# A change to a kernel

A Trainium2 kernel in Tile. Each change is traced through the code before it is run; then its result is given, and at the end why.

## The inputs

From the reference program:

~~~python
D_MODEL = 1024
BATCH = 1
SEQ = 512
DEPTH = 1
HEAD_DIM = 64
D_MIX = D_MODEL
D_MIX_A = D_MIX // 2
D_MIX_B = D_MIX - D_MIX_A
N_HEADS_A = D_MIX_A // HEAD_DIM
DIFF_QK_DIM = HEAD_DIM // 2
N_HEADS_B = D_MIX_B // HEAD_DIM
GQA_GROUP = 4
N_KV_B = N_HEADS_B // GQA_GROUP
D_FF = ((8 * D_MODEL // 3 + 127) // 128) * 128
GRID_W = 64
ROPE_THETA = 10000.0
ROPE_AXIS_DIM = HEAD_DIM // 2
N_BUCKETS = 32
MAX_DISTANCE = 128
Q_BLOCK = 128
EPS = 1e-6
COLS_QA = N_HEADS_A * 2 * DIFF_QK_DIM
COLS_KA = N_HEADS_A * 2 * DIFF_QK_DIM
COLS_VA = N_HEADS_A * HEAD_DIM
COLS_QB = N_HEADS_B * HEAD_DIM
COLS_KB = N_KV_B * HEAD_DIM
COLS_VB = N_KV_B * HEAD_DIM
D_IN_PROJ = COLS_QA + COLS_KA + COLS_VA + COLS_QB + COLS_KB + COLS_VB
kernel_name = "hybrid_diffattn_gqa_axialrope_macaron"
_first_inputs = setup_inputs
_narrow_inputs = setup_inputs
~~~

The reference program's inputs, by name, type and shape:

~~~text
x: float32 [1, 512, 1024]
ffn1_norm: float32 [1, 1024]
ffn1_w_gate: float32 [1, 1024, 2816]
ffn1_w_up: float32 [1, 1024, 2816]
ffn1_w_down: float32 [1, 2816, 1024]
mix_norm: float32 [1, 1024]
w_in: float32 [1, 1024, 2304]
lambda_q1: float32 [1, 32]
lambda_k1: float32 [1, 32]
lambda_q2: float32 [1, 32]
lambda_k2: float32 [1, 32]
diff_subln: float32 [1, 64]
q_norm: float32 [1, 64]
k_norm: float32 [1, 64]
rel_bias: float32 [32, 8]
w_out: float32 [1, 1024, 1024]
ffn2_norm: float32 [1, 1024]
ffn2_w_gate: float32 [1, 1024, 2816]
ffn2_w_up: float32 [1, 1024, 2816]
ffn2_w_down: float32 [1, 2816, 1024]
final_norm: float32 [1024]
~~~

## The kernel

This version passes the check below.

~~~python
from contextlib import ExitStack
import numpy as np
import concourse.bacc as bacc
import concourse.bass as bass
import concourse.tile as tile
from concourse import mybir
from concourse.bass_utils import run_bass_kernel_spmd
from concourse.masks import make_identity
F32 = mybir.dt.float32
F32R = mybir.dt.float32r
AF = mybir.ActivationFunctionType
ALU = mybir.AluOpType
AX = mybir.AxisListType
P = 128
S = 512
D = 1024
DFF = 2816
NK = D // P
NF = DFF // P
NT = S // P
EPS = 1e-6
BIG = 3.0e38
WARM = 10
KEEP = 3
JOIN = "VDD"
FILL_ORDER = ("qk1", "qk2", "va1", "qk3", "kv", "qb0", "qb1")
BANKS = {"A": 2, "B": 3, "C": 1, "D": 2}
O_TAGS = ("D", "DDBB")
AHEAD = 200
AHEAD_OF_A = 16.0
FILLS = (2.75, 2.75, 2.75, 2.75, 1.0, 1.0, 1.0, 1.0, 2.0)
LAG_T = 3
LAG_V = 4
NJ = NF // 2
NXG = 14
NAMES = [
    "x", "ffn1_norm", "ffn1_w_gate", "ffn1_w_up", "ffn1_w_down", "mix_norm", "w_in",
    "lambda_q1", "lambda_k1", "lambda_q2", "lambda_k2", "diff_subln", "q_norm", "k_norm",
    "rel_bias", "w_out", "ffn2_norm", "ffn2_w_gate", "ffn2_w_up", "ffn2_w_down", "final_norm",
]
def bucket_onehot():
    rel = np.arange(-511, 513)
    n = np.abs(rel)
    nf = np.maximum(n, 1).astype(np.float32)
    large = 8 + (np.log(nf / np.float32(8)) / np.float32(np.log(16.0)) * np.float32(8)).astype(np.int32)
    large = np.minimum(large, 15)
    b = np.where(rel > 0, 16, 0) + np.where(n < 8, n, large)
    return -(np.arange(32)[:, None] == b[None, :]).astype(np.float32)
def rope_tables():
    pos = np.arange(S)
    inv = np.float32(10000.0) ** (-np.arange(0, 32, 2, dtype=np.float32) / np.float32(32))
    row = (pos // 64).astype(np.float32)
    col = (pos % 64).astype(np.float32)
    ang = np.concatenate([row[:, None] * inv[None], col[:, None] * inv[None]], axis=-1)
    c = np.repeat(np.cos(ang), 2, axis=1)
    s = np.repeat(np.sin(ang), 2, axis=1)
    s[:, 0::2] *= np.float32(-1)
    return np.stack([c, s], axis=1).astype(np.float32)
class Blocks:
    def __init__(self, tc, pool, specs, ahead):
        self.tc, self.nc, self.pool, self.specs, self.ahead = tc, tc.nc, pool, specs, ahead
        self.raw, self.split = {}, {}
        self.nload = self.nsplit = 0
        self.fpool = None
    def load(self, upto):
        while self.nload < min(upto, len(self.specs)):
            i = self.nload
            name, kind, shape, parts = self.specs[i]
            t = self.pool.tile([P] + shape, F32, tag="raw", name=f"raw_{name}", bufs=2)
            for dst, src in parts:
                self.nc.sync.dma_start(out=t[dst], in_=src)
            self.raw[i] = t
            self.nload += 1
    def pair(self, shape, name):
        return [self.pool.tile([P] + shape, F32R, tag=w, name=f"{w}_{name}", bufs=2) for w in ("hi", "lo")]
    def parts(self, hi, lo, src):
        self.nc.scalar.copy(out=hi, in_=src)
        self.nc.vector.tensor_sub(lo, src, hi.bitcast(F32))
    def convert(self, upto):
        while self.nsplit < min(upto, len(self.specs)):
            i = self.nsplit
            self.load(i + 1)
            name, kind, shape, _ = self.specs[i]
            if kind == "gate_up" and self.fpool is None:
                return
            t = self.raw.pop(i)
            self.split[i] = getattr(self, kind)(t, shape, name)
            self.nsplit += 1
    def plain(self, t, shape, name):
        hi, lo = self.pair(shape, name)
        step = (shape[0] + 1) // 2
        for a in range(0, shape[0], step):
            b = min(shape[0], a + step)
            self.parts(hi[:, a:b, :], lo[:, a:b, :], t[:, a:b, :])
        return hi, lo
    def gate_up(self, t, shape, name):
        b11, b12, b21, b22 = t[:, 0:4, 0:P], t[:, 0:4, P:], t[:, 4:8, 0:P], t[:, 4:8, P:]
        hi, lo = self.pair(shape, name)
        T = {}
        for n, x, y in ((3, b22, b12), (1, b12, b11), (2, b22, b12), (4, b21, None)):
            if n != 1:
                T[n] = self.fpool.tile([P, 4, P], F32, tag="T", name=f"T{n}_{name}", bufs=3)
            eng = self.nc.gpsimd if n in (3, 2) else self.nc.vector
            eng.tensor_sub(b12 if n == 1 else T[n], x, T[2] if n == 4 else y)
        out = {1: (hi[:, 0:4, 0:P], lo[:, 0:4, 0:P]), 5: (hi[:, 0:4, P:], lo[:, 0:4, P:]),
               2: (hi[:, 4:8, 0:P], lo[:, 4:8, 0:P]), 3: (hi[:, 4:8, P:], lo[:, 4:8, P:])}
        self.parts(hi[:, 4:8, :], lo[:, 4:8, :], t[:, 4:8, :])
        self.parts(hi[:, 0:4, :], lo[:, 0:4, :], t[:, 0:4, :])
        for p, n in ((7, 3), (6, 2), (4, 4)):
            h, l = (self.fpool.tile([P, 4, P], F32R, tag=f"t{w}", name=f"t{w}{n}_{name}", bufs=4) for w in "hl")
            self.parts(h, l, T[n])
            out[p] = h, l
        return out
    def get(self, i, further=True):
        if not further:
            self.convert(i + 1)
            self.load(i + 2)
            return self.split.pop(i)
        with self.tc.high_priority(self.ahead):
            self.convert(i + 1)
            self.load(i + 2)
            self.convert(i + 2)
            self.load(i + 3)
        return self.split.pop(i)
def build(ctx, tc, a, out):
    nc = tc.nc
    PS = bass.MemoryType.PSUM
    x = a["x"][0]
    rows = lambda w, n: w.rearrange("(k p) c -> p k c", p=P)
    w_in = a["w_in"][0].rearrange("(k p) c -> p k c", p=P)
    w_out = a["w_out"][0].rearrange("(k p) c -> p k c", p=P)
    ffn = []
    for i in (1, 2):
        ffn.append([a[f"ffn{i}_w_{n}"][0].rearrange("(k p) c -> p k c", p=P) for n in ("gate", "up", "down")])
    const = ctx.enter_context(tc.tile_pool(name="const", bufs=1))
    keep = ctx.enter_context(tc.tile_pool(name="keep", bufs=1))
    wpool = ctx.enter_context(tc.tile_pool(name="wpool", bufs=2))
    xgpool = ctx.enter_context(tc.tile_pool(name="xgpool", bufs=1))
    psum = ctx.enter_context(tc.tile_pool(name="psum", bufs=1, space=PS))
    dram = ctx.enter_context(tc.tile_pool(name="dram", bufs=1, space=bass.MemoryType.DRAM))
    def bank(tag, name):
        return psum.tile([P, 512], F32, tag=tag, name=name, bufs=BANKS[tag])
    specs, at = [], {}
    def add(key, name, kind, shape, parts):
        at[key] = len(specs)
        specs.append((name, kind, shape, parts))
    full = slice(None)
    for i in (0, 1):
        g, u, d = ffn[i]
        for j in range(NJ):
            for m, w in (("g", g), ("u", u)):
                cs = slice(256 * j, 256 * j + 256)
                if (i, j) == (0, 0):
                    parts = [((full, slice(0, 4)), w[:, 0:4, cs]), ((full, slice(4, 8)), w[:, 4:8, cs])]
                else:
                    parts = [(full, w[:, :, cs])]
                add((m, i, j), f"{m}{i}{j}", "gate_up" if j else "plain", [NK, 256], parts)
        for j in range(NJ):
            add(("d", i, j), f"d{i}{j}", "plain", [2, D], [(full, d[:, 2 * j:2 * j + 2, :])])
        if i == 0:
            cols = {"va0": 1024, "va1": 1280, "kv": 2048, "qb0": 1536, "qb1": 1792}
            for nm in ("va0", "qk0") + FILL_ORDER:
                if nm in cols:
                    parts = [(full, w_in[:, :, cols[nm]:cols[nm] + 256])]
                else:
                    c = P * int(nm[2])
                    parts = [((full, full, slice(0, P)), w_in[:, :, c:c + P]),
                             ((full, full, slice(P, 2 * P)), w_in[:, :, 512 + c:512 + c + P])]
                add(nm, nm, "plain", [NK, 256], parts)
            for part in (0, 1):
                for h in (0, 1):
                    add(("o", part, h), f"o{part}{h}", "plain", [4, 512],
                        [(full, w_out[:, 4 * part:4 * part + 4, 512 * h:512 * h + 512])])
    blocks = Blocks(tc, wpool, specs, AHEAD)
    ordered = []
    def matmul(*args, **kw):
        i = nc.tensor.matmul(*args, **kw)
        if ordered:
            tc.keep_in_program_order(i)
    def transpose(*args):
        i = nc.tensor.transpose(*args)
        if ordered:
            tc.keep_in_program_order(i)
    def mm3(ps, lh, ll, rh, rl, start, stop):
        matmul(ps, lh, rh, start=start, stop=False)
        matmul(ps, lh, rl, start=False, stop=False)
        matmul(ps, ll, rh, start=False, stop=stop)
    ident = const.tile([P, P], F32, name="ident")
    make_identity(nc, ident)
    mhalf = const.tile([P, 16], F32, name="mhalf")
    nc.vector.memset(mhalf, -0.5)
    ffn_cm = tc.tile_pool(name="ffn1", bufs=1, reuse_waits="tile")
    fpool = blocks.fpool = ffn_cm.__enter__()
    warm = fpool.tile([P, S], F32R, tag="T", name="warm", bufs=3)
    nc.vector.memset(warm.bitcast(F32), 0.0)
    pw = bank("A", "warm_ps")
    for i in range(WARM):
        nc.tensor.matmul(pw, warm[:, :P], warm, start=True, stop=True)
    xv = x.rearrange("(t p) c -> p t c", p=P)
    xn = [keep.tile([P, D], F32, name=f"xn{t}") for t in range(NT)]
    def gain_rows(src):
        g = fpool.tile([P, D], F32, tag="ut", name="G", bufs=1)
        nc.sync.dma_start(out=g, in_=src.partition_broadcast(P))
        return g
    nc.sync.dma_start(out=xn[0], in_=xv[:, 0, :])
    nc.sync.dma_start(out=xn[1], in_=xv[:, 1, :])
    blocks.load(1)
    gcol = {}
    for nm in ("ffn1", "mix", "ffn2"):
        gcol[nm] = const.tile([P, NK], F32, name=f"gcol_{nm}")
        nc.sync.dma_start(out=gcol[nm], in_=a[f"{nm}_norm"][0].rearrange("(k p) -> p k", p=P))
        if nm == "ffn1":
            for t in (2, 3):
                nc.sync.dma_start(out=xn[t], in_=xv[:, t, :])
            blocks.load(2)
    def rsqrt(ss, tag):
        r = const.tile([P, 1], F32, tag="r", name=f"r_{tag}", bufs=4)
        total = ss
        if ss.shape[-1] == 2:
            nc.vector.tensor_add(r, ss[:, 0:1], ss[:, 1:2])
            total = r
        nc.vector.tensor_scalar(out=r, in0=total, scalar1=1.0 / D, scalar2=EPS, op0=ALU.mult, op1=ALU.add)
        last["pool"] = nc.gpsimd.tensor_tensor(out=r, in0=r, in1=mhalf[:, 0:1], op=ALU.pow).ins
        return r
    last = {}
    def after_last():
        stack_ = ExitStack()
        for e in ("act", "dve", "pool"):
            stack_.enter_context(tc.issue_after(last[e]))
        return stack_
    def root(t, tag, parts=2):
        z = fpool.tile([P, D], F32, tag="g1", name=f"z_{tag}{t}", bufs=2)
        ss = const.tile([P, 2], F32, tag="ss", name=f"ss_{tag}{t}", bufs=4)
        for h in range(parts):
            c = slice(D // parts * h, D // parts * (h + 1))
            nc.scalar.activation(z[:, c], xn[t][:, c], AF.Square, accum_out=ss[:, h:h + 1])
        return rsqrt(ss[:, :parts], f"{tag}{t}"), z
    def half_T(half, tags, tag, between=None, parts=2):
        ps = [bank(tags[kp], f"xt_{tag}{half}{kp}") for kp in range(4)]
        for i in range(2):
            t = 2 * half + i
            r, z = root(t, tag, parts)
            nc.vector.tensor_scalar_mul(z, xn[t], r)
            for k in range(NK):
                c = 256 * (k % 2) + P * i
                nc.tensor.transpose(ps[k // 2][:, c:c + P], z[:, P * k:P * k + P], ident)
            if between:
                between()
        return [(p.rearrange("p (k s) -> p k s", k=2)[:, e, :]) for p in ps for e in range(2)]
    def gained(hl, e, p, gain):
        last["act"] = nc.scalar.activation(hl[0][:, e, :], p, AF.Copy, scale=gain).ins
        last["dve"] = nc.vector.scalar_tensor_tensor(out=hl[1][:, e, :], in0=p, scalar=gain,
                                              in1=hl[0][:, e, :].bitcast(F32), op0=ALU.mult, op1=ALU.subtract).ins
    def pair_of(name):
        return [xgpool.tile([P, 4, 256], F32R, tag="xg", name=f"{name}{w}", bufs=NXG) for w in "hl"]
    def left_first(g, tag, between=None, parts=2):
        ps = half_T(0, "DDBB", tag, between, parts)
        L, raw = {}, {}
        for n in ("A11", "A12"):
            L[n] = pair_of(f"{n}{tag}")
            raw[n] = fpool.tile([P, 4, 256], F32, tag="H", name=f"{n}r{tag}", bufs=NJ)
        for k in range(NK):
            gained(L["A11" if k < 4 else "A12"], k % 4, ps[k], g[:, k:k + 1])
        for k in range(NK):
            nc.scalar.activation(raw["A11" if k < 4 else "A12"][:, k % 4, :], ps[k], AF.Copy, scale=g[:, k:k + 1])
        return L, raw
    def left_second(L, raw, g, tag, parts):
        ps = half_T(1, "BCDD", tag, None, parts)
        L["A21"] = [fpool.tile([P, 4, 256], F32R, tag="H", name=f"A21{w}{tag}", bufs=NJ) for w in "hl"]
        L["A22"] = pair_of(f"A22{tag}")
        for n in ("A21", "S1"):
            raw[n] = fpool.tile([P, 4, 256], F32, tag="H", name=f"{n}r{tag}", bufs=NJ)
        for k in range(NK):
            gained(L["A21" if k < 4 else "A22"], k % 4, ps[k], g[:, k:k + 1])
        for k in range(4):
            last["act"] = nc.scalar.activation(raw["A21"][:, k, :], ps[k], AF.Copy, scale=g[:, k:k + 1]).ins
            last["dve"] = nc.vector.scalar_tensor_tensor(
                out=raw["S1"][:, k, :], in0=ps[4 + k], scalar=g[:, 4 + k:5 + k],
                in1=raw["A21"][:, k, :], op0=ALU.mult, op1=ALU.add).ins
    def left_sums(L, raw, tag):
        for n, x_, y_ in (("S2", "S1", "A11"), ("S1", None, None), ("S3", "A11", "A21"), ("S4", "A12", "S2")):
            if x_:
                raw[n] = fpool.tile([P, 4, 256], F32, tag="H", name=f"{n}r{tag}", bufs=NJ)
                nc.vector.tensor_sub(raw[n], raw[x_], raw[y_])
            L[n] = pair_of(f"{n}{tag}")
            nc.scalar.copy(out=L[n][0], in_=raw[n])
            nc.vector.tensor_sub(L[n][1], raw[n], L[n][0].bitcast(F32))
    OPERAND = {1: "A11", 2: "A12", 3: "S4", 4: "A22", 5: "S1", 6: "S2", 7: "S3"}
    def gate_up(i, L, raw, second, other):
        H = []
        n = 0
        for j in range(NJ):
            Hj = fpool.tile([P, 4, 256], F32, tag="H", name=f"H{i}_{j}", bufs=NJ)
            g1 = fpool.tile([P, 4, 256], F32, tag="g1", name=f"g1_{i}_{j}", bufs=2)
            if j == 0:
                first_blocks(i, L, raw, Hj, g1, second)
            else:
                if other:
                    other(j)
                for m in "gu":
                    one_block(i, j, m, L, Hj, g1, n)
                    n += 1
            H.append(Hj)
        return H
    def first_blocks(i, L, raw, Hj, g1, second):
        ps = {(m, c): bank("A" if m == "g" else "B", f"{m}{i}_0{c}") for m in "gu" for c in range(2)}
        w = {}
        def products(m, r_):
            wh, wl = w[m]
            for c in range(2):
                o = ps[m, c][:, 256 * r_:256 * r_ + 256]
                cs = slice(P * c, P * c + P)
                for k in range(NK):
                    xh, xl = L[f"A{r_ + 1}{k // 4 + 1}"]
                    mm3(o, wh[:, k, cs], wl[:, k, cs], xh[:, k % 4, :], xl[:, k % 4, :],
                        start=k == 0, stop=k == NK - 1)
        w["g"] = blocks.get(at["g", i, 0], further=False)
        products("g", 0)
        with after_last():
            w["u"] = blocks.get(at["u", i, 0], further=False)
        second()
        products("u", 0)
        with after_last():
            left_sums(L, raw, f"f{i + 1}")
            blocks.convert(at["g", i, 1] + 1)
        for m in "gu":
            products(m, 1)
        for c in range(2):
            o = lambda m: ps[m, c].rearrange("p (r s) -> p r s", r=2)
            nc.scalar.activation(g1[:, c::2, :], o("g"), AF.Silu)
            nc.vector.scalar_tensor_tensor(out=Hj[:, c::2, :], in0=o("u"), scalar=0.5, in1=g1[:, c::2, :],
                                           op0=ALU.mult, op1=ALU.mult)
    def one_block(i, j, m, L, Hj, g1, n):
        w = blocks.get(at[(m, i, j)])
        nm = f"{m}{i}_{j}"
        acc = {}
        def product(p, c, half=0):
            if c not in acc:
                acc[c] = bank({"a": "A", "b": "B", "c": "CB"[n % 2], "d": "D"}[c], f"{c}{nm}")
            ps = acc[c][:, 256 * half:256 * half + 256]
            wh, wl = w[p]
            xh, xl = L[OPERAND[p]]
            for k in range(4):
                mm3(ps, wh[:, k, :], wl[:, k, :], xh[:, k, :], xl[:, k, :], start=k == 0, stop=k == 3)
            return acc[c].rearrange("p (u s) -> p u s", u=2)
        product(1, "a")
        p1 = fpool.tile([P, 1, 256], F32, tag="tmp", name=f"p1{nm}", bufs=2)
        nc.scalar.copy(out=p1[:, 0, :], in_=acc["a"][:, 0:256])
        product(2, "b")
        b_ = product(6, "b", 1)
        dst = g1 if m == "g" else fpool.tile([P, 4, 256], F32, tag="ut", name=f"ut{nm}", bufs=1)
        nc.vector.tensor_add(dst[:, 0::3, :], b_, p1.to_broadcast([P, 2, 256]))
        product(5, "c")
        c_ = product(7, "c", 1)
        nc.vector.tensor_add(dst[:, 1:3, :], c_, dst[:, 3:4, :].to_broadcast([P, 2, 256]))
        nc.vector.tensor_add(dst[:, 3, :], c_[:, 0, :], dst[:, 2, :])
        product(3, "d")
        d_ = product(4, "d", 1)
        nc.vector.tensor_add(dst[:, 1:3, :], d_, dst[:, 1:3, :])
        if m == "g":
            nc.scalar.activation(g1, g1, AF.Silu)
        else:
            nc.vector.scalar_tensor_tensor(out=Hj, in0=dst, scalar=0.5, in1=g1, op0=ALU.mult, op1=ALU.mult)
    LAST = 1
    def down(i, H, done):
        acc = {}
        for t, tags in ((2, "DD"), (3, "BB"), (0, "AA"), (1, "CB")):
            for h in range(2):
                acc[t, h] = bank(tags[h], f"dn{i}{t}{h}")
        ready = {}
        def left(j):
            if j < NJ and j not in ready:
                with tc.high_priority(AHEAD):
                    hl = pair_of(f"h{i}{j}")
                    nc.scalar.copy(out=hl[0], in_=H[j])
                    nc.vector.tensor_sub(hl[1], H[j], hl[0].bitcast(F32))
                    ready[j] = hl
        def products(js, w, t, halves=(0, 1)):
            for j in js:
                for c in range(2):
                    s = 2 * (t // 2) + c
                    hh, hl = (x_[:, s, P * (t % 2):P * (t % 2) + P] for x_ in ready[j])
                    for h in halves:
                        cs = slice(512 * h, 512 * h + 512)
                        mm3(acc[t, h], hh, hl, w[j][0][:, c, cs], w[j][1][:, c, cs],
                            start=j == 0 and c == 0, stop=j == NJ - 1 and c == 1)
        w = {}
        for j in range(NJ):
            left(j)
            w[j] = blocks.get(at["d", i, j])
            left(j + 1)
            if j < NJ - LAST:
                for t in range(NT):
                    products([j], w, t)
        for t in (2, 3, 0, 1):
            for h in range(2):
                products(range(NJ - LAST, NJ), w, t, (h,))
                cs = slice(512 * h, 512 * h + 512)
                nc.vector.tensor_add(xn[t][:, cs], acc[t, h], xn[t][:, cs])
            done(t)
    def temp(shape, name):
        return fpool.tile(shape, F32, tag="H", name=name, bufs=NJ)
    def temp_r(shape, name):
        return fpool.tile(shape, F32R, tag="H", name=name, bufs=NJ)
    toep = []
    tabs = {}
    subln = const.tile([P, 1], F32, name="subln")
    nlam = const.tile([P, 1], F32, name="nlam")
    def small_things(j):
        if j == 1:
            bias_inputs()
        if j == 3:
            bias_rows()
            other_tables()
    oh = []
    def bias_inputs():
        for j in range(2):
            nc.sync.dma_start(out=subln[64 * j:64 * j + 64, :], in_=a["diff_subln"].rearrange("o k -> k o"))
        nc.vector.tensor_scalar_mul(subln, subln, 0.8)
        relb = const.tile([32, 8], F32, name="relb")
        nc.sync.dma_start(out=relb, in_=a["rel_bias"])
        rbh = const.tile([32, 8], F32R, name="rbh")
        rbl = const.tile([32, 8], F32R, name="rbl")
        nc.vector.tensor_copy(rbh, relb)
        nc.vector.tensor_sub(rbl, relb, rbh.bitcast(F32))
        oh.append((rbh, rbl))
        for h in range(2):
            onehot = temp([32, 512], f"onehot{h}")
            nc.sync.dma_start(out=onehot, in_=a["c_onehot"][:, 512 * h:512 * h + 512])
            oh_r = temp_r([32, 512], f"onehot_r{h}")
            nc.vector.tensor_copy(oh_r, onehot)
            oh.append(oh_r)
    def bias_rows():
        nbd = dram.tile([8, D], F32, name="nbd")
        rbh, rbl = oh[0]
        for h in range(2):
            pb = bank("B", f"pb{h}")
            nc.tensor.matmul(pb[:8, :], rbh, oh[1 + h], start=True, stop=False)
            nc.tensor.matmul(pb[:8, :], rbl, oh[1 + h], start=False, stop=True)
            nb = temp([8, 512], f"nb{h}")
            nc.vector.tensor_copy(nb, pb[:8, :])
            nc.sync.dma_start(out=nbd[:, 512 * h:512 * h + 512], in_=nb)
        for h in range(8):
            td = dram.tile([P, D], F32, name=f"toep{h}")
            nc.sync.dma_start(out=td, in_=nbd[h, :].partition_broadcast(P))
            toep.append(td)
    def other_tables():
        lam4 = temp([P, 4, 32], "lam4")
        for i, nm in enumerate(("lambda_q1", "lambda_k1", "lambda_q2", "lambda_k2")):
            nc.sync.dma_start(out=lam4[:, i, :], in_=a[nm][0].partition_broadcast(P))
        lsum = const.tile([P, 2], F32, name="lsum")
        ltmp = temp([P, 2, 32], "ltmp")
        nc.vector.tensor_mul(ltmp, lam4[:, 0::2, :], lam4[:, 1::2, :])
        nc.vector.reduce_sum(lsum, ltmp, axis=AX.X)
        nc.scalar.activation(lsum, lsum, AF.Exp)
        nc.vector.tensor_sub(nlam, lsum[:, 1:2], lsum[:, 0:1])
        nc.vector.tensor_scalar_add(nlam, nlam, -0.2)
        rope = temp([P, NT, 2, 64], "rope")
        nc.sync.dma_start(out=rope, in_=a["c_rope"].rearrange("(t p) s d -> p t s d", p=P))
        for nm, scale in (("q", 0.125), ("k", 1.0)):
            gb = temp([P, 64], f"gb_{nm}")
            nc.sync.dma_start(out=gb, in_=a[f"{nm}_norm"][0].partition_broadcast(P))
            cg = const.tile([P, NT, 64], F32, name=f"cg_{nm}")
            sg = const.tile([P, NT, 64], F32, name=f"sg_{nm}")
            if scale != 1.0:
                nc.vector.tensor_scalar_mul(gb, gb, scale)
            nc.vector.tensor_mul(cg, rope[:, :, 0, :], gb[:, None, :].to_broadcast([P, NT, 64]))
            for e in range(2):
                nc.vector.tensor_mul(sg[:, :, e::2], rope[:, :, 1, e::2],
                                     gb[:, None, 1 - e::2].to_broadcast([P, NT, 32]))
            tabs[nm] = (cg, sg)
    def first_half(g, tag, between=None, parts=2):
        L, raw = left_first(g, tag, between, parts)
        return L, raw, lambda: left_second(L, raw, g, tag, parts)
    def keep_warm():
        for _ in range(KEEP):
            nc.tensor.matmul(pw, warm[:, :P], warm, start=True, stop=True)
    L, raw, second = first_half(gcol["ffn1"], "f1", keep_warm, 1)
    H = gate_up(0, L, raw, second, small_things)
    xg = []
    def mix_half(half):
        if not xg:
            for k in range(NK):
                t = xgpool.tile([P, 2, S], F32R, tag="xg", name=f"xm{k}", bufs=NXG)
                xg.append((t[:, 0, :], t[:, 1, :]))
        s = slice(256 * half, 256 * half + 256)
        for k, p in enumerate(half_T(half, "DDBB", "mx")):
            gained([x_[:, None, s] for x_ in xg[k]], 0, p, gcol["mix"][:, k:k + 1])
    down(0, H, lambda t: mix_half(t // 2) if t % 2 else None)
    blocks.fpool = None
    ffn_cm.__exit__(None, None, None)
    ap_cm = tc.tile_pool(name="attn", bufs=1)
    ap_ = ap_cm.__enter__()
    st = {}
    def proj_qk(pair):
        nm = f"qk{pair}"
        whi, wlo = blocks.get(at[nm])
        res = []
        for h in range(2):
            ps = bank("D", f"p{nm}{h}")
            cs = slice(P * h, P * h + P)
            for k in range(NK):
                mm3(ps, whi[:, k, cs], wlo[:, k, cs], *xg[k], start=k == 0, stop=k == NK - 1)
                yield 1.0
            hi, lo = (ap_.tile([P, S], F32R, tag="hl", name=f"{nm}{h}{w}", bufs=8) for w in "hl")
            if h == 1:
                nc.scalar.copy(out=hi, in_=ps)
                nc.vector.tensor_sub(lo, ps, hi.bitcast(F32))
            else:
                scale = -(32.0 ** -0.5)
                nc.scalar.activation(hi, ps, AF.Copy, scale=scale)
                nc.vector.scalar_tensor_tensor(out=lo, in0=ps, scalar=scale, in1=hi.bitcast(F32),
                                               op0=ALU.mult, op1=ALU.subtract)
            res.append((hi, lo))
        qk.append(stacks(*res, nm))
    def stack(nm, hl, order, j):
        t = pa.tile([P, S], F32R, tag="st", name=f"st_{nm}{j}", bufs=8)
        for g in range(len(order)):
            nc.sync.dma_start(out=t[32 * g:32 * g + 32, :].bitcast(F32),
                              in_=hl[order[g]][32 * j:32 * j + 32, :].bitcast(F32))
        return t
    def proj_N(nm, evac, tag="D"):
        whi, wlo = blocks.get(at[nm])
        for t2 in (1, 0):
            ps = bank(tag, f"p{nm}{t2}")
            for i in range(2):
                t = 2 * t2 + i
                o = ps[:, 256 * i:256 * i + 256]
                ts_ = slice(P * t, P * t + P)
                for k in range(NK):
                    mm3(o, xg[k][0][:, ts_], xg[k][1][:, ts_], whi[:, k, :], wlo[:, k, :],
                        start=k == 0, stop=k == NK - 1)
                    yield 0.5
            for i in range(2):
                evac(ps[:, 256 * i:256 * i + 256], 2 * t2 + i)
        st[nm] = True
    pa_cm = tc.tile_pool(name="attnA", bufs=1, reuse_waits="tile")
    pa = pa_cm.__enter__()
    va = pa.tile([P, NT, 512], F32, name="va")
    vst = xgpool.tile([P, NT, 2, P], F32R, tag="xg", name="vst", bufs=NXG)
    OT = [None] * 8
    def ev_va(c0):
        def ev(ps, t):
            nc.scalar.copy(out=va[:, t, c0:c0 + 256], in_=ps)
        return ev
    def rms_rope(ps, t, n, tab, name):
        cg, sg = tab
        y = ap_.tile([P, n, 64], F32, tag="rp", name=f"ry_{name}", bufs=4)
        nc.scalar.copy(out=y.rearrange("p n d -> p (n d)"), in_=ps)
        sq = ap_.tile([P, n, 64], F32, tag="rp", name=f"rq_{name}", bufs=4)
        nc.scalar.activation(sq.rearrange("p n d -> p (n d)"), ps, AF.Square)
        f = ap_.tile([P, n], F32, tag="rf", name=f"rf_{name}", bufs=2)
        nc.vector.reduce_sum(f, sq, axis=AX.X)
        nc.vector.tensor_scalar(out=f, in0=f, scalar1=1.0 / 64, scalar2=EPS,
                                op0=ALU.mult, op1=ALU.add)
        nc.gpsimd.tensor_tensor(out=f, in0=f, in1=mhalf[:, :n], op=ALU.pow)
        for e in range(2):
            nc.gpsimd.tensor_mul(sq[:, :, e::2], y[:, :, 1 - e::2],
                                 sg[:, t, None, e::2].to_broadcast([P, n, 32]))
        nc.vector.tensor_mul(y, y, cg[:, t, None, :].to_broadcast([P, n, 64]))
        nc.vector.tensor_add(y, y, sq)
        return y, f
    qn = {}
    k2 = []
    def ev_kv(ps, t):
        v = ps[:, 128:256].rearrange("p (g d) -> p g d", g=2)
        nc.scalar.copy(out=vst[:, t, :, 0:64], in_=v)
        nc.vector.tensor_sub(vst[:, t, :, 64:128], v, vst[:, t, :, 0:64].bitcast(F32))
        y, f = rms_rope(ps[:, :128], t, 2, tabs["k"], f"k{t}")
        d = ap_.tile([P, 2, 64], F32, tag="qn", name=f"kn{t}", bufs=4)
        nc.vector.tensor_mul(d, y, f[:, :, None].to_broadcast([P, 2, 64]))
        qn["k", t] = d
    def ev_qb(c):
        def ev(ps, t):
            y, f = rms_rope(ps, t, 4, tabs["q"], f"q{c}{t}")
            d = ap_.tile([P, 4, 64], F32, tag="qn", name=f"qn{c}{t}", bufs=4)
            nc.vector.tensor_mul(d, y, f[:, :, None].to_broadcast([P, 4, 64]))
            qn[c, t] = d
        return ev
    def head_T(key, h, name):
        pt = bank("B", f"hT_{name}")
        for t in range(NT):
            transpose(pt[:64, P * t:P * t + P], qn[key, t][:, h, :], ident)
        return pt[:64, :]
    def make_k2():
        both = xgpool.tile([P, 2, S], F32R, tag="xg", name="k2", bufs=NXG)
        for g in range(2):
            pt = head_T("k", g, f"k{g}")
            t = both[:, g, :]
            nc.scalar.copy(out=t[0:64, :], in_=pt)
            nc.vector.tensor_sub(t[64:128, :], pt, t[0:64, :].bitcast(F32))
            k2.append(t)
    def pv(ps, pt_sb, v):
        for j in range(NT):
            matmul(ps, pt_sb[:, P * j:P * j + P], v(j), start=j == 0, stop=j == NT - 1)
    def transposed(pm, name):
        pt = bank("B", f"pt_{name}")
        for j in range(NT):
            transpose(pt[:, P * j:P * j + P], pm[:, P * j:P * j + P], ident)
        sb = pa.tile([P, S], F32, tag="PT", name=f"PT_{name}", bufs=2)
        nc.scalar.copy(out=sb, in_=pt)
        return sb
    def finish_O(o, c, pool, scale, tag):
        pt = bank("B", f"ot_{c}")
        for t in range(NT):
            transpose(pt[:, P * t:P * t + P], o[:, t, :], ident)
        both = pool.tile([P, 2, S], F32R, tag=tag, name=f"ot{c}", bufs=NXG)
        hi, lo = both[:, 0, :], both[:, 1, :]
        nc.scalar.activation(hi, pt, AF.Copy, scale=scale)
        nc.vector.scalar_tensor_tensor(out=lo, in0=pt, scalar=scale, in1=hi.bitcast(F32),
                                       op0=ALU.mult, op1=ALU.subtract)
        OT[c] = (hi, lo)
    def A_scores(u):
        pair, h, qt = u["pair"], u["h"], u["qt"]
        head, n = 2 * pair + h, u["name"]
        if qt == 0:
            T = pa.tile([P, 896], F32, tag="T", name=f"T{head}", bufs=2)
            td = toep[head]
            nc.sync.dma_start(out=T, in_=bass.AP(tensor=td.tensor, offset=td.offset + 127, ap=[[D - 1, P], [1, 896]]))
            st["T", head] = T
            if h == 0:
                st["l", u["kind"], pair] = ap_.tile([P, NT, 2], F32, tag="l1", name=f"l1_{pair}", bufs=2)
        T, l1 = st["T", head], st["l", u["kind"], pair]
        q4, k4 = qk[pair]
        m = ap_.tile([P, 2], F32, tag="m", name=f"m_{n}", bufs=4)
        l2 = ap_.tile([P, 1], F32, tag="l2", name=f"l2_{n}", bufs=4)
        u["p"], u["l2"] = [], l2
        for s in range(2):
            ps = bank("A", f"s{n}{s}")
            matmul(ps, q4[h, s][:96, P * qt:P * qt + P], k4[h, s][:96, :], start=True, stop=True)
            sc = ap_.tile([P, S], F32, tag="s", name=f"s_{n}{s}", bufs=4)
            nc.vector.tensor_tensor_reduce(out=sc, in0=ps, in1=T[:, 384 - P * qt:896 - P * qt], scale=1.0,
                                           scalar=BIG, op0=ALU.add, op1=ALU.min, accum_out=m[:, s:s + 1])
            nc.scalar.activation(sc, sc, AF.Exp, bias=m[:, s:s + 1], scale=-1.0,
                                 accum_out=l1[:, qt, h:h + 1] if s == 0 else l2)
            u["p"].append(sc)
    def A_join(u):
        l2 = u["l2"]
        how = JOIN[u["qt"] % len(JOIN)]
        l1 = st["l", "A", u["pair"]][:, u["qt"], u["h"]:u["h"] + 1]
        p1, p2 = u["p"]
        pm = pa.tile([P, S], F32, tag="pm", name=f"pm_{u['name']}", bufs=3)
        nc.vector.reciprocal(l2, l2)
        if how == "D":
            nc.vector.tensor_scalar(out=l2, in0=l2, scalar1=l1, scalar2=nlam, op0=ALU.mult, op1=ALU.mult)
            nc.vector.scalar_tensor_tensor(out=pm, in0=p2, scalar=l2, in1=p1, op0=ALU.mult, op1=ALU.add)
        else:
            nc.gpsimd.tensor_mul(l2, l2, l1)
            nc.gpsimd.tensor_mul(l2, l2, nlam)
            nc.vector.tensor_scalar_mul(pm, p2, l2)
            nc.gpsimd.tensor_add(pm, pm, p1)
        u["P"] = pm
    def out_of(u):
        key = "po", u["kind"], u["pair"]
        if key not in st:
            st[key] = bank("C", f"po{u['kind']}{u['pair']}")
        return st[key].rearrange("p (t h d) -> p t h d", t=NT, h=2)
    def A_out(u):
        pair, l1 = u["pair"], st["l", "A", u["pair"]]
        o = ap_.tile([P, NT, 2, 64], F32, tag="sq", name=f"o{pair}", bufs=1)
        o_ = o.rearrange("p t h d -> p (t h d)")
        sq = ap_.tile([P, S], F32, tag="acc", name=f"osq{pair}", bufs=1)
        nc.scalar.copy(out=o_, in_=st["po", "A", pair])
        nc.scalar.activation(sq, st["po", "A", pair], AF.Square)
        f = ap_.tile([P, NT, 2], F32, tag="of", name=f"of{pair}", bufs=2)
        e = ap_.tile([P, NT, 2], F32, tag="oc", name=f"oc{pair}", bufs=2)
        nc.vector.scalar_tensor_tensor(out=e, in0=l1, scalar=EPS, in1=l1, op0=ALU.mult, op1=ALU.mult)
        nc.vector.reduce_sum(f, sq.rearrange("p (t h d) -> p t h d", t=NT, h=2), axis=AX.X)
        nc.vector.scalar_tensor_tensor(out=f, in0=f, scalar=1.0 / 64, in1=e, op0=ALU.mult, op1=ALU.add)
        nc.gpsimd.tensor_tensor(out=f, in0=f, in1=mhalf[:, :8].rearrange("p (t h) -> p t h", h=2), op=ALU.pow)
        nc.vector.tensor_mul(o, o, f[:, :, :, None].to_broadcast([P, NT, 2, 64]))
        st["o", "A", pair] = o
    def B_heads(head):
        pt = head_T(head // 4, head % 4, f"q{head}")
        qh = ap_.tile([P, S], F32R, tag="hl", name=f"qh{head}", bufs=8)
        ql = ap_.tile([P, S], F32R, tag="hl", name=f"ql{head}", bufs=8)
        nc.scalar.copy(out=qh[0:64, :], in_=pt)
        nc.vector.tensor_sub(ql[0:64, :], pt, qh[0:64, :].bitcast(F32))
        for t in (qh, ql):
            nc.sync.dma_start(out=t[64:128, :].bitcast(F32), in_=t[0:64, :].bitcast(F32))
        st["q", head] = (qh, ql)
    def B_scores(u):
        pair, h, qt, n = u["pair"], u["h"], u["qt"], u["name"]
        head = 2 * pair + h
        qh, ql = st["q", head]
        ps = bank("A", f"s{n}")
        qs = slice(P * qt, P * qt + P)
        matmul(ps, qh[:, qs], k2[head // 4], start=True, stop=False)
        matmul(ps, ql[:, qs], k2[head // 4], start=False, stop=True)
        m = ap_.tile([P, 2], F32, tag="m", name=f"m_{n}", bufs=4)
        nc.vector.tensor_reduce(out=m[:, 0:1], in_=ps, op=ALU.max, axis=AX.X, negate=True)
        pool = st["pb"] if "pb" in st else ap_
        pm = pool.tile([P, S], F32, tag="s", name=f"p_{n}", bufs=4)
        nc.scalar.activation(pm, ps, AF.Exp, bias=m[:, 0:1], scale=1.0, accum_out=m[:, 1:2])
        u["P"], u["m"] = pm, m
    def B_join(u):
        l = u["m"][:, 1:2]
        nc.vector.reciprocal(l, l)
        nc.gpsimd.tensor_mul(u["P"], u["P"], l.to_broadcast([P, S]))
    def B_T(u):
        pt = bank("B", f"pt_{u['name']}")
        for j in range(NT):
            transpose(pt[:, P * j:P * j + P], u["P"][:, P * j:P * j + P], ident)
        key = "PTB", u["pair"], u["h"]
        if key not in st:
            st[key] = [st["pb"].tile([P, NT, S], F32R, tag="PT", name=f"PT{c}_{u['name']}", bufs=4) for c in "hl"]
        hi, lo = (t[:, :, P * u["qt"]:P * u["qt"] + P] for t in st[key])
        pv_ = pt.rearrange("p (j q) -> p j q", j=NT)
        nc.scalar.copy(out=hi, in_=pv_)
        nc.vector.tensor_sub(lo, pv_, hi.bitcast(F32))
    def B_pv(u):
        pair, h = u["pair"], u["h"]
        if u["qt"] < NT - 1:
            return
        po = bank("C", f"poB{pair}{h}")
        hi, lo = st["PTB", pair, h]
        for j in range(NT):
            v = vst[:, j, pair // 2, :]
            matmul(po, v, hi[:, j, :], start=j == 0, stop=False)
            matmul(po, v, lo[:, j, :], start=False, stop=j == NT - 1)
        if h == 0:
            st["o", "B"] = ap_.tile([P, S], F32, tag="sq", name=f"oB{pair}", bufs=1)
        o2 = ap_.tile([64, S], F32, tag="acc", name=f"o2_{pair}{h}", bufs=1)
        nc.scalar.copy(out=o2, in_=po[64:128, :])
        nc.vector.tensor_add(st["o", "B"][64 * h:64 * h + 64, :], po[0:64, :], o2)
        if h == 1:
            both = xgpool.tile([P, 2, S], F32R, tag="xg", name=f"otB{pair}", bufs=NXG)
            hi, lo = both[:, 0, :], both[:, 1, :]
            blocks.parts(hi, lo, st["o", "B"])
            OT[4 + pair] = hi, lo
    def weights_T(u):
        if u["kind"] == "A":
            u["PT"] = transposed(u["P"], u["name"])
        else:
            B_T(u)
    def times_v(u):
        if u["kind"] == "A":
            c = 64 * (2 * u["pair"] + u["h"])
            pv(out_of(u)[:, u["qt"], u["h"], :], u["PT"], lambda j: va[:, j, c:c + 64])
        else:
            B_pv(u)
    def last_of_pair(u):
        return u["h"] == 1 and u["qt"] == NT - 1
    def O_T(u):
        o = st["o", u["kind"], u["pair"]].rearrange("p t h d -> p t (h d)")
        finish_O(o, u["pair"], xgpool, subln, "xg")
    HI_LO_Q, HI_LO_K = (0, 0, 1), (1, 0, 0)
    def stacks(qt, kt, nm):
        q4, k4 = {}, {}
        for j in range(4):
            q4[j // 2, j % 2] = stack(f"q{nm}", qt, HI_LO_Q, j)
            k4[j // 2, j % 2] = stack(f"k{nm}", kt, HI_LO_K, j)
        return q4, k4
    def out_proj(part):
        for hh in range(2):
            whi, wlo = blocks.get(at[("o", part, hh)])
            group = (2, 4)[part] if hh == 0 else 1
            cols = slice(512 * hh, 512 * hh + 512)
            for t0 in range(0, NT, group):
                ps = {}
                for cc in ((0, 1, 2), (3,)):
                    for t in range(t0, t0 + group):
                        d = 4 * hh + t
                        if t not in ps:
                            ps[t] = bank(O_TAGS[part][d % len(O_TAGS[part])], f"po{part}_{d}")
                        ts_ = slice(P * t, P * t + P)
                        for c in cc:
                            while OT[4 * part + c] is None:
                                yield None
                            oh, ol = OT[4 * part + c]
                            mm3(ps[t], oh[:, ts_], ol[:, ts_], whi[:, c, :], wlo[:, c, :], start=c == 0, stop=c == 3)
                            yield 1.0
                for t in range(t0, t0 + group):
                    nc.vector.tensor_add(xn[t][:, cols], ps[t], xn[t][:, cols])
                if part == 1 and hh == 1 and t0 == 1:
                    st["half_done"]()
    qk = []
    def run(*gens):
        for g in gens:
            for _ in g:
                pass
    def chain(*items):
        for g in items:
            if callable(g):
                g()
            else:
                yield from g
    def when(ready, g):
        while not ready():
            yield None
        yield from g
    with after_last():
        blocks.convert(at["qk0"] + 1)
    run(proj_N("va0", ev_va(0), "A"), proj_qk(0))
    units = [dict(kind=kind, pair=pair, h=h, qt=qt, name=f"{kind}{2 * pair + h}_{qt}")
             for kind in "AB" for pair in range(4) for h in range(2) for qt in range(NT)]
    jobs = {"va1": lambda: proj_N("va1", ev_va(256)), "kv": lambda: proj_N("kv", ev_kv),
            "qb0": lambda: proj_N("qb0", ev_qb(0)), "qb1": lambda: proj_N("qb1", ev_qb(1))}
    def projections():
        for nm in FILL_ORDER:
            yield from jobs[nm]() if nm in jobs else proj_qk(int(nm[2]))
            if nm == "kv":
                make_k2()
    filler = chain(projections(), when(lambda: OT[2] is not None, out_proj(0)),
                   when(lambda: OT[6] is not None, out_proj(1)))
    due = 0.0
    def fill(amount):
        nonlocal due
        due += amount
        while due > 0:
            w = next(filler, None)
            if w is None:
                due = 0.0
                break
            due -= w
    n = len(units)
    def need(ready):
        while not ready():
            next(filler)
    def at_lag(i, lag):
        return units[i - lag] if 0 <= i - lag < n else None
    ordered.append(True)
    fill(AHEAD_OF_A)
    for i in range(n + LAG_V):
        rate = FILLS[i // 8]
        u = at_lag(i, LAG_V)
        if u:
            times_v(u)
        u = at_lag(i, 0)
        if u and u["kind"] == "A":
            need(lambda: len(qk) > u["pair"] and (u["pair"] < 2 or "va1" in st))
        v = at_lag(i, -3)
        if v and v["kind"] == "B" and v["qt"] == 0:
            head = 2 * v["pair"] + v["h"]
            need(lambda: len(k2) == 2 and all((head // 4, t) in qn for t in range(NT)))
            B_heads(head)
        if u:
            (A_scores if u["kind"] == "A" else B_scores)(u)
        u = at_lag(i, 1)
        if u:
            (A_join if u["kind"] == "A" else B_join)(u)
        u = at_lag(i, LAG_V)
        if u and u["kind"] == "A" and last_of_pair(u):
            A_out(u)
            if u["pair"] == 3:
                pa_cm.__exit__(None, None, None)
                pb_cm = tc.tile_pool(name="attnB", bufs=1, reuse_waits="tile")
                st["pb"] = pb_cm.__enter__()
        fill(rate / 2)
        u = at_lag(i, LAG_T)
        if u:
            weights_T(u)
        u = at_lag(i, LAG_V + 1)
        if u and u["kind"] == "A" and last_of_pair(u):
            O_T(u)
        fill(rate / 2)
    ordered.clear()
    pb_cm.__exit__(None, None, None)
    ap_cm.__exit__(None, None, None)
    ffn_cm = tc.tile_pool(name="ffn2", bufs=1, reuse_waits="tile")
    fpool = blocks.fpool = ffn_cm.__enter__()
    begun = []
    st["half_done"] = lambda: begun.extend(first_half(gcol["ffn2"], "f2"))
    run(filler)
    L, raw, second = begun
    H = gate_up(1, L, raw, second, None)
    G = fpool.tile([P, D], F32, tag="ut", name="G", bufs=1)
    nc.sync.dma_start(out=G, in_=a["final_norm"].partition_broadcast(P))
    ov = out.rearrange("(t p) c -> p t c", p=P)
    def finish(t):
        r, y = root(t, "fin")
        xg_ = fpool.tile([P, D], F32, tag="H", name=f"xg_fin{t}", bufs=NJ)
        for h in range(2):
            c = slice(512 * h, 512 * h + 512)
            nc.vector.tensor_mul(xg_[:, c], xn[t][:, c], G[:, c])
        for h in range(2):
            c = slice(512 * h, 512 * h + 512)
            if h == 0:
                nc.vector.tensor_scalar_mul(y[:, c], xg_[:, c], r)
            else:
                nc.scalar.activation(y[:, c], xg_[:, c], AF.Copy, scale=r)
            (nc.sync if h == 0 else nc.scalar).dma_start(out=ov[:, t, c], in_=y[:, c])
    down(1, H, finish)
    ffn_cm.__exit__(None, None, None)
def kernel(**inputs):
    nc = bacc.Bacc("TRN2", target_bir_lowering=False, num_devices=1)
    arrays = {n: np.ascontiguousarray(inputs[n]) for n in NAMES}
    arrays["c_onehot"] = bucket_onehot()
    arrays["c_rope"] = rope_tables()
    a = {n: nc.dram_tensor(n, v.shape, mybir.dt.from_np(v.dtype), kind="ExternalInput").ap()
         for n, v in arrays.items()}
    out = nc.dram_tensor("out", (1, S, D), F32, kind="ExternalOutput").ap()
    with tile.TileContext(nc, schedule_with_timeline_sim=True) as tc, ExitStack() as ctx:
        build(ctx, tc, a, out[0])
    r = run_bass_kernel_spmd(nc, [arrays], core_ids=[0])
    return np.asarray(r.results[0]["out"])
~~~

## The check

Each version is built for the chip and then run in the instruction-level simulator with its race detector on. The run must end, and the outputs must be finite and agree with the reference within bounds. A version can fail by a data race, a semaphore race, a deadlock, NaN or inf, wrong values, a read of memory that it has not written, or a refusal by the build. The simulator fills memory that was never written with NaN and refuses most reads of bytes that still belong to an earlier tile. Tile gives a tile its slot at its first write; tiles of one tag take their slots in the order in which the code first writes them, while other ready work may be reordered; a deadlock over slots is found when the kernel is built.

## Change 1, to the kernel above

~~~diff
--- before.py
+++ after.py
@@ -28,9 +28,10 @@
 O_TAGS = ("D", "DDBB")
 AHEAD = 200
 AHEAD_OF_A = 16.0
-FILLS = (2.75, 2.75, 2.75, 2.75, 1.0, 1.0, 1.0, 1.0, 2.0)
+FILLS = (3.0, 3.0, 3.0, 2.6, 1.3, 1.1, 1.1, 1.1, 2.0)
 LAG_T = 3
-LAG_V = 4
+LAG_V = {"A": 4, "B": 5}
+LAG_O = 7
 NJ = NF // 2
 NXG = 14
 NAMES = [
@@ -567,13 +568,13 @@
         nc.scalar.copy(out=vst[:, t, :, 0:64], in_=v)
         nc.vector.tensor_sub(vst[:, t, :, 64:128], v, vst[:, t, :, 0:64].bitcast(F32))
         y, f = rms_rope(ps[:, :128], t, 2, tabs["k"], f"k{t}")
-        d = ap_.tile([P, 2, 64], F32, tag="qn", name=f"kn{t}", bufs=4)
+        d = ap_.tile([P, 2, 64], F32, tag="qn", name=f"kn{t}", bufs=8)
         nc.vector.tensor_mul(d, y, f[:, :, None].to_broadcast([P, 2, 64]))
         qn["k", t] = d
     def ev_qb(c):
         def ev(ps, t):
             y, f = rms_rope(ps, t, 4, tabs["q"], f"q{c}{t}")
-            d = ap_.tile([P, 4, 64], F32, tag="qn", name=f"qn{c}{t}", bufs=4)
+            d = ap_.tile([P, 4, 64], F32, tag="qn", name=f"qn{c}{t}", bufs=8)
             nc.vector.tensor_mul(d, y, f[:, :, None].to_broadcast([P, 4, 64]))
             qn[c, t] = d
         return ev
@@ -798,9 +799,10 @@
             "qb0": lambda: proj_N("qb0", ev_qb(0)), "qb1": lambda: proj_N("qb1", ev_qb(1))}
     def projections():
         for nm in FILL_ORDER:
-            yield from jobs[nm]() if nm in jobs else proj_qk(int(nm[2]))
-            if nm == "kv":
-                make_k2()
+            for w, g in enumerate(jobs[nm]() if nm in jobs else proj_qk(int(nm[2]))):
+                yield g
+                if nm == "qb0" and w == 15:
+                    make_k2()
     filler = chain(projections(), when(lambda: OT[2] is not None, out_proj(0)),
                    when(lambda: OT[6] is not None, out_proj(1)))
     due = 0.0
@@ -821,11 +823,8 @@
         return units[i - lag] if 0 <= i - lag < n else None
     ordered.append(True)
     fill(AHEAD_OF_A)
-    for i in range(n + LAG_V):
+    for i in range(n + LAG_V["B"]):
         rate = FILLS[i // 8]
-        u = at_lag(i, LAG_V)
-        if u:
-            times_v(u)
         u = at_lag(i, 0)
         if u and u["kind"] == "A":
             need(lambda: len(qk) > u["pair"] and (u["pair"] < 2 or "va1" in st))
@@ -839,18 +838,22 @@
         u = at_lag(i, 1)
         if u:
             (A_join if u["kind"] == "A" else B_join)(u)
-        u = at_lag(i, LAG_V)
-        if u and u["kind"] == "A" and last_of_pair(u):
-            A_out(u)
-            if u["pair"] == 3:
-                pa_cm.__exit__(None, None, None)
-                pb_cm = tc.tile_pool(name="attnB", bufs=1, reuse_waits="tile")
-                st["pb"] = pb_cm.__enter__()
         fill(rate / 2)
+        for kind, lag in LAG_V.items():
+            u = at_lag(i, lag)
+            if not u or u["kind"] != kind:
+                continue
+            times_v(u)
+            if kind == "A" and last_of_pair(u):
+                A_out(u)
+                if u["pair"] == 3:
+                    pa_cm.__exit__(None, None, None)
+                    pb_cm = tc.tile_pool(name="attnB", bufs=1, reuse_waits="tile")
+                    st["pb"] = pb_cm.__enter__()
         u = at_lag(i, LAG_T)
         if u:
             weights_T(u)
-        u = at_lag(i, LAG_V + 1)
+        u = at_lag(i, LAG_O)
         if u and u["kind"] == "A" and last_of_pair(u):
             O_T(u)
         fill(rate / 2)
~~~

### Trace

**1. The hunks in order.**
- Constants: `FILLS` keeps nine entries, `LAG_V` becomes a dict, and `LAG_O = 7` is new.
- `qn` tag in `ap_`: `bufs=4` becomes 8, at both places that use it.
- `projections()`: `make_k2()` moves from after `kv` to the middle of `qb0`. This touches bank tag B, one `xg` slot and the `kn` tiles.
- Loop head: the range becomes `n + LAG_V["B"]`, and the early `times_v` goes.
- Loop tail: `times_v`, `A_out` and the `pa`/`pb` switch move behind the first `fill`. B runs at lag 5 and `O_T` at lag 7. This touches bank C and tags `sq`, `acc`, `PT`, `pm`.

**2. Loop bounds and the dict.** n = 64, so i runs 0 to 68 and `FILLS[68 // 8]` is index 8, the last entry. `LAG_V` is read only in the range and in `.items()`. At i=4 the A lag gives unit 0, and B gives none because 4-5 is negative. At i=35 A gives 31, while B gives 30, whose kind is A, so it is skipped. At i=36 A gives 32 (kind B) and B gives 31 (kind A), so nothing runs. At i=37 B gives 32, and at i=68 it gives 63. Every unit gets exactly one `times_v`.

**3. Is PT ready before it is read, and are slots enough?** For A, `u["PT"]` is set at lag 3 and read at lag 4. Within an iteration `times_v(i-4)` now comes just before `weights_T(i-3)`, so two `PT` slots suffice. `pm` holds i-1, i-2 and i-3 at `A_join`; unit i-4 was transposed one iteration earlier. Three slots match.

For B, one head owns two `PT` tiles out of four. Head 0 (units 32 to 35) is read at i=40. Head 1 opens at i=39 and takes the other two. Head 2 opens with unit 40 at i=43, after the read at 40. No slot waits on a later instruction.

**4. Does `pa` close too early, or `pb` open too late?** At i=35, `times_v(31)`, `A_out` and the exit run in that order, and then `weights_T(32)` needs `st["pb"]`, set a few lines above. `B_scores` of units 32 to 35 run before that and fall to `ap_` through `pool = st["pb"] if "pb" in st else ap_`: four tiles, four `s` slots, whose older holders (units 30 and 31) are read by the join at i=32 at the latest. Remaining `pa` users would be stacks or `va1`, but `need` forced `qk3` before unit 24. `O_T(31)` at i=38 reads `o`, which is in `ap_`, and writes `xgpool`. Nothing touches `pa` after its exit.

**5. Single-slot tags.** `sq` has one buffer. `A_out` of pair p is at i=8p+11, `O_T` at 8p+14, the next `A_out` at 8p+19. For pair 3, `O_T` is at 38, and `oB0` is allocated at the first `B_pv` with qt=3, unit 35, i=40. The reader always precedes the new writer. Bank C: pair p+1 first writes at i=8p+12, after `A_out` at 8p+11, and `poB00` comes at 40. `l1` has two slots: pair p+2 takes one at 8p+16, after 8p+11.

**6. `make_k2` inside `qb0`.** `proj_N` yields 2 × 2 × 8 = 32 times. w=15 is t2=1, i=1, k=7, the last `mm3` of that bank with `stop` true, so no accumulation group is cut. On resumption `make_k2()` runs before the inner generator evacuates t=2,3. It reads `qn["k", t]`; all four were set when `kv` ended. Its tile `k2` is written before `B_scores(32)`, because `need(len(k2) == 2 and ...)` at i=29 drives the filler. Cumulative fill at the start of i=29 is 16+72+13 = 101, past 96 where `qb0` ends, so this is met anyway.

Slots of `qn`: `kn` takes four, `qn0` four, `qn1` reuses those of `kn`, whose last readers are the transposes of `make_k2`, earlier on the tensor queue. Heads 0 to 3 keep `qn0` undisturbed. That also removes a wait of `qb1` on `B_heads`.

**7. Space, since `qn` grows by 4096 bytes.** Per partition:
- const: about 5216 (four `cg`/`sg` of 1024, `ident` 512, the rest small tiles at 32 bytes).
- keep: 4 × 4096 = 16384.
- wpool: 6 × 8192 = 49152.
- xgpool: 14 × 4096 = 57344. Subtotal 128096.
- attn: hl 16384, rp 4096, qn 8192, s 8192, sq 2048, acc 2048, small 512: 41472.
- attnA: va 8192, st 16384, T 7168, pm 6144, PT 4096: 41984.

The total is 211552. The Trainium skill's SBUF page gives 224 - 16, about 208 KiB, or about 212,800, leaving about 1,200 bytes. For comparison ffn1 needs 128096 + 81920 = 210016. attnB is 8192 + 32768 = 40960, less than attnA. It fits, narrowly; an unseen builder reservation over about 1,200 bytes would break it, and none is printed.

**8. `xg` slots.** xm 8, vst, k2, ot0 to ot3 make 14 of 14. `otB0` is first written at unit 39, i=44. `qb1` ends at cumulative 112: 108.8 after i=31, plus 1.3 per trip, so about i=34. The xm tiles are free by then.

**9. Can the faster fill jam the tensor queue?** `st` has eight slots, one pair. Stacks of pair 1 wait for unit 7, and `qk3`'s `hl` tiles wait for those stacks. `qk3` spans 48 to 64, from i≈10.7, behind the scores of unit 7 in program order. Head 0's `hl` at i=29 waits for stacks 2, hence unit 15. All of these point backwards.

**10. Output projections.** `out_proj(0)` spans 112 to 144. It needs OT[2] (i=30) and OT[3] after six yields, at 118; the sum after i=37 is 116.6, and OT[3] comes at 38. It holds the two D banks, which nothing else then uses. `out_proj(1)` starts near i=62, after OT[6] at i=60. It takes a B bank after six yields, about i=65 or 66, and a second about i=67. `B_T(63)` at i=66 still has free B banks out of three. OT[7] arrives at i=68 through bank C, so the group ends. The yields left cannot reach `st["half_done"]()` inside the loop; it is set before `run(filler)`.

**11. Legality and values.** No new engine operand appears: transposes, copies and matmuls are unchanged, only moved. The per-quarter groups in bank C each complete before the next begins, so the `first_mm` clearing described on the Trainium skill's PSUM page drops no partial sum.

**12. Weighing.** No fault was followed to a failure. The riskiest new access is `O_T` reading the single-slot `sq` tile three trips after `A_out`; `if u["qt"] < NT - 1: return` at lag 5 delays the next writer to i=40, behind i=38. The residual doubt is the margin of about 1,200 bytes. The forecast is a pass.

Verdict before the run: it passes the check (chance of passing: 88 in 100).

### Result

The version passed the check. It also gave the right result on a Trainium2 chip.

## Why change 1 passed

A near version deadlocked:

~~~text
DeadlockException: Deadlock detected!
Tile qn12_5774 (needed by I-5775, InstTensorTensor from kernel.py::578) is waiting for a slot of tag 'qn' of pool 'attn' (bufs=4); all of that tag's slots are held by qn00_5579, qn01_5593, qn02_5419, qn03_5433.
Tile ry_q11_5963 (needed by I-5964, InstTensorCopy from kernel.py::550) is waiting for a slot of tag 'rp' of pool 'attn' (bufs=4); all of that tag's slots are held by rq_q10_5951, ry_q10_5949, ry_q12_5762, ry_q13_5776.
Tile rf_q10_5953 (needed by I-5954, InstTensorReduce from kernel.py::554) is waiting for a slot of tag 'rf' of pool 'attn' (bufs=2); all of that tag's slots are held by rf_q12_5766, rf_q13_5780.
[cut]
~~~

From that version to this one:

~~~diff
--- before.py
+++ after.py
@@ -569,5 +569,5 @@
         nc.vector.tensor_sub(vst[:, t, :, 64:128], v, vst[:, t, :, 0:64].bitcast(F32))
         y, f = rms_rope(ps[:, :128], t, 2, tabs["k"], f"k{t}")
-        d = ap_.tile([P, 2, 64], F32, tag="qn", name=f"kn{t}", bufs=4)
+        d = ap_.tile([P, 2, 64], F32, tag="qn", name=f"kn{t}", bufs=8)
         nc.vector.tensor_mul(d, y, f[:, :, None].to_broadcast([P, 2, 64]))
         qn["k", t] = d
@@ -575,5 +575,5 @@
         def ev(ps, t):
             y, f = rms_rope(ps, t, 4, tabs["q"], f"q{c}{t}")
-            d = ap_.tile([P, 4, 64], F32, tag="qn", name=f"qn{c}{t}", bufs=4)
+            d = ap_.tile([P, 4, 64], F32, tag="qn", name=f"qn{c}{t}", bufs=8)
             nc.vector.tensor_mul(d, y, f[:, :, None].to_broadcast([P, 4, 64]))
             qn[c, t] = d
~~~

The riskiest place is the `qn` tag, made dangerous by the faster `FILLS`. Heads 0 to 3 read `qn00` to `qn03`; the last reader is `B_heads(3)`, at i=41 (unit 44).

With four slots, `qn12` must wait for those reads, as the message says: its holders are `qn00`, `qn01`, `qn02`, `qn03`. `ry_q11` and `rf_q10` then wait too, so the second `qb1` bank of tag D is not emptied. `out_proj(0)` starts at 112, and after three yields (115) its second bank needs that slot. Filler stands at 108.8 after i=31 and 115.3 after i=36, so these matmuls are written before i=41, and `keep_in_program_order` holds the transposes behind them. The D link is likely, since the message is cut.

With `bufs=8`, the `kn` and `qn0` tiles fill the slots, and `qn1` replaces `kn`, whose last readers are `make_k2()` in the middle of `qb0`. Nothing then waits on later heads.

The first kernel had `bufs=4` too. Its slower fills protected it: 104 after i=31, 113 after i=40, so 115 came after `B_heads(3)`. The deciding rule comes from the code and the message: a slot is freed only after its holder's last reader, and ordered tensor instructions cannot overtake.

The trace in hindsight. Step 6 decided it: `qn1` "reuses those of `kn`" and "removes a wait of `qb1` on `B_heads`". It stated this as a side effect. Step 10 had the pacing (`out_proj(0)` from 112, 116.6 after i=37) and the two D banks, but did not place the second bank at 115 or join it to that wait, and step 12 ranked the `sq` tile as riskiest instead, so the chain through tags `rp`, `rf` and D stayed unnamed.

The recount of 211552 bytes, with about 1,200 left, stands; the pass settles step 7's doubt about an unseen reservation. Step 7 rested on that unprinted matter and said so.

To carry over. When a filler is paced faster in a kernel with ordered tensor instructions, compare the step at which each tile's last reader is written with the step at which a later matmul needs a bank whose emptying waits for that tile's slot.
